# A change to a kernel

A Trainium2 kernel in raw Bass. Each change is traced through the code before it is run; then its result is given, and at the end why.

## The inputs

From the reference program:

~~~python
D_MODEL = 2048
BATCH = 1
SEQ = 256
DEPTH = 1
Q_BLOCK = 128
SWA_HEADS = 8
SWA_KV_HEADS = 2
SWA_HEAD_DIM = 64
SWA_WINDOW = 128
SB_HEADS = 4
SB_HEAD_DIM = 128
NSA_HEADS = 8
NSA_KV_HEADS = 2
NSA_HEAD_DIM = 64
CMP_BLOCK = 32
CMP_STRIDE = 16
CMP_HIDDEN = 256
SEL_BLOCK = 64
SEL_TOPK = 8
NSA_WINDOW = 512
D_FF = -(-8 * D_MODEL // (3 * 256)) * 256
NEG = -1e30
SEL_FORCE = 1e9
RMS_EPS = 1e-6
IN_SPLITS = (
    SWA_HEADS * SWA_HEAD_DIM, SWA_KV_HEADS * SWA_HEAD_DIM, SWA_KV_HEADS * SWA_HEAD_DIM,
    SB_HEADS * SB_HEAD_DIM, SB_HEADS * SB_HEAD_DIM, SB_HEADS * SB_HEAD_DIM,
    NSA_HEADS * NSA_HEAD_DIM,
    NSA_KV_HEADS * NSA_HEAD_DIM, NSA_KV_HEADS * NSA_HEAD_DIM,
    NSA_KV_HEADS * NSA_HEAD_DIM, NSA_KV_HEADS * NSA_HEAD_DIM,
    NSA_KV_HEADS * NSA_HEAD_DIM, NSA_KV_HEADS * NSA_HEAD_DIM,
    3 * NSA_HEADS,
    3 * D_MODEL,
)
N_IN = sum(IN_SPLITS)
kernel_name = "hybrid_swa_stickbreak_nsa_block"
_drawn_inputs = setup_inputs
def setup_inputs(seed: int = 0) -> dict:
    key = jax.random.key(seed)
    ks = jax.random.split(key, 20)
    f32 = jnp.float32
    def nrm(k, shape, fan_in):
        return jax.random.normal(k, shape, f32) * (fan_in ** -0.5)
    def gain(k, shape):
        return 1.0 + 0.02 * jax.random.normal(k, shape, f32)
    cmp_in = CMP_BLOCK * NSA_HEAD_DIM
    w_a = SWA_HEADS * SWA_HEAD_DIM
    w_b = SB_HEADS * SB_HEAD_DIM
    w_c = NSA_HEADS * NSA_HEAD_DIM
    return {
        "x": jax.random.normal(ks[0], (BATCH, SEQ, D_MODEL), f32),
        "norm_mix": gain(ks[1], (DEPTH, D_MODEL)),
        "w_in": nrm(ks[2], (DEPTH, D_MODEL, N_IN), D_MODEL),
        "swa_sinks": 0.5 * jax.random.normal(ks[3], (DEPTH, SWA_HEADS), f32),
        "cmp_pe_k": 0.1 * jax.random.normal(ks[4], (DEPTH, CMP_BLOCK, NSA_HEAD_DIM), f32),
        "cmp_w1_k": nrm(ks[5], (DEPTH, cmp_in, CMP_HIDDEN), cmp_in),
        "cmp_w2_k": nrm(ks[6], (DEPTH, CMP_HIDDEN, NSA_HEAD_DIM), CMP_HIDDEN),
        "cmp_pe_v": 0.1 * jax.random.normal(ks[7], (DEPTH, CMP_BLOCK, NSA_HEAD_DIM), f32),
        "cmp_w1_v": nrm(ks[8], (DEPTH, cmp_in, CMP_HIDDEN), cmp_in),
        "cmp_w2_v": nrm(ks[9], (DEPTH, CMP_HIDDEN, NSA_HEAD_DIM), CMP_HIDDEN),
        "w_branch_swa": nrm(ks[10], (DEPTH, w_a, D_MODEL), w_a),
        "w_branch_sb": nrm(ks[11], (DEPTH, w_b, D_MODEL), w_b),
        "w_branch_nsa": nrm(ks[12], (DEPTH, w_c, D_MODEL), w_c),
        "w_out": nrm(ks[13], (DEPTH, D_MODEL, D_MODEL), D_MODEL),
        "norm_ffn": gain(ks[14], (DEPTH, D_MODEL)),
        "w_gate": nrm(ks[15], (DEPTH, D_MODEL, D_FF), D_MODEL),
        "w_up": nrm(ks[16], (DEPTH, D_MODEL, D_FF), D_MODEL),
        "w_down": nrm(ks[17], (DEPTH, D_FF, D_MODEL), D_FF),
        "norm_final": gain(ks[18], (D_MODEL,)),
    }
def setup_inputs(seed=0):
    import zlib
    import numpy as np
    out = dict(_drawn_inputs(seed))
    spreads = {}
    factors = {'norm_mix': 4.566,
     'swa_sinks': 21.219,
     'cmp_pe_k': 8.0,
     'cmp_pe_v': 2.958,
     'norm_ffn': 4.038,
     'norm_final': 8.078}
    for name, (base, spread) in spreads.items():
        noise = np.random.default_rng([zlib.crc32(name.encode()), seed]).standard_normal(out[name].shape)
        drawn = base * np.exp(spread * noise) if base else spread * noise
        out[name] = jnp.asarray(drawn.astype(out[name].dtype))
    for name, factor in factors.items():
        out[name] = (out[name] * factor).astype(out[name].dtype)
    return out
~~~

## The kernel

This version passes the check below. Parts that the changes do not touch are left out, as marked.

~~~python
from contextlib import ExitStack
import concourse.bass as bass
from concourse import mybir
F32 = mybir.dt.float32
F32R = mybir.dt.float32r
ALU = mybir.AluOpType
ACT = mybir.ActivationFunctionType
AX_X = mybir.AxisListType.X
P = 128
TT = 2
S = TT * P
D = 2048
KD = D // P
W = 512
NC_D = D // W
FF = 5632
KF = FF // P
NC_F = FF // W
HD = 64
HEADS = 8
PAIRS = HEADS // 2
SB_HEADS = 4
N_CMP = 15
NP_CMP = 16
MLP_W = 256
EPS = 1e-6
NEG = -1.0e35
SCALE = 0.125
SB_SCALE = float(128) ** -0.5
QA, KA, VA = 0, 512, 640
QB, KB, VB = 768, 1280, 1792
QC, KCMP, VCMP, KSEL, VSEL, KWIN, VWIN = 2304, 2816, 2944, 3072, 3200, 3328, 3456
GC, NGC = 3584, 24
GATES = 3608
N_PROJ = GATES
WQ = 480
UK = 2
RING = 4
UPC = KD // UK
N_QKV = -(-N_PROJ // WQ)
U_MIX = N_QKV * UPC
U_OUT = U_MIX + 12 * UPC + 12 * 2
U_FFN = U_OUT + NC_D * UPC
LAG = 3
Q4 = W // 2
HALVES = ((0, 6), (6, NC_F))
KH = 4 * max(b - a for a, b in HALVES)
SEVEN = (0, 1, 2, 4, 5, 7)
DOWN_SEVEN = ((1, 4, 6, 9), (1, 4, 7))
DOWN_COLS = ((1, 2, 3), (1, 2))
SIG = 6
LINE = 512
MOVING, STATIONARY = 128, 192
X_PIECES = [(0, W // 2), (W // 2, W)] + [(_c * W, (_c + 1) * W) for _c in range(1, NC_D)]
GATE_COL = [GATES + 2 * D, GATES, GATES + D]
def mix_plan():
    plan, u = [], U_MIX
    for g in range(12):
        plan.append(("gate", g, u))
        u += UPC
        if g >= 5:
            plan.append(("branch", g - 5, u))
            u += 2
    for b in range(7, 12):
        plan.append(("branch", b, u))
        u += 2
    assert u == U_OUT
    return plan
MIX = mix_plan()
CHUNKS = [("qkv", c, c * UPC, UPC) for c in range(N_QKV)]
CHUNKS += [(k, i, u, {"gate": UPC, "branch": 2}[k]) for k, i, u in MIX]
CHUNKS += [("out", c, U_OUT + c * UPC, UPC) for c in range(NC_D)]
Q_FFN = len(CHUNKS)
def ffn_plan():
    plan = []
    for h, (a, b) in enumerate(HALVES):
        for i in range(a, b):
            g, up = ([(what, i, j) for j in range(UPC)] for what in ("gate", "up"))
            plan += g[0:5] if i == a else [last[4], g[0], g[1], g[2], last[5], last[6], last[7], g[3], g[4]]
            plan += [up[0], g[5], g[6], up[1], g[7], up[2], up[3]]
            last = up
        d = [[("down", (h, c), j) for j in range(2 * (b - a))] for c in range(NC_D)]
        plan += [d[0][0], last[4], d[0][1], last[5], d[0][2], last[6], last[7]] + d[0][3:] + d[1] + d[2] + d[3]
    return plan
FFN = ffn_plan()
U_END = U_FFN + len(FFN)
AT = {entry: U_FFN + n for n, entry in enumerate(FFN)}
GATE_END = {AT["gate", i, UPC - 1]: i for i in range(NC_F)}
GATE_END_0 = AT["gate", 0, UPC - 1]
UP_END = {AT["up", i, UPC - 1]: i for i in range(NC_F)}
ACT_T_AT = {AT[("down", (h, 0), 5) if i == b - 1 else ("gate", i + 1, 5)]: i
            for h, (a, b) in enumerate(HALVES) for i in range(a, b)}
ACT_LO_AT = {v if i + 1 in (b for _, b in HALVES) else v + LAG: i for v, i in ACT_T_AT.items()}
KD_H = [2 * (b - a) for a, b in HALVES]
DOWN_END = {AT["down", (h, c), KD_H[h] - 1]: (h, c) for h in range(2) for c in range(NC_D)}
LAST_DOWN = (1, NC_D - 1)
LAST_BANK = 6
def by_sevens(h, c):
    return c in DOWN_COLS[h]
def folded(h, c):
    return sum((g, b) <= (h, c) for g in range(2) for b in DOWN_COLS[g])
def is_seven(u):
    if not U_FFN <= u < U_END:
        return False
    what, i, j = FFN[u - U_FFN]
    if what == "down":
        return by_sevens(*i) and j in DOWN_SEVEN[i[0]]
    return what == "up" and j in SEVEN
SEVENS = [u for u in range(U_FFN, U_END) if is_seven(u)]
N_SEVEN = {u: n for n, u in enumerate(SEVENS)}
DOWN_MID = {AT["down", (h, c), DOWN_SEVEN[h][-1]]: (h, c) for h in range(2) for c in DOWN_COLS[h]}
ACT_SUM_AT = {AT["down", (h, 0), 3 + 2 * n]: (h, n) for h in range(2) for n in range(len(DOWN_SEVEN[h]))}
def act_sums(h, n):
    return h * len(DOWN_SEVEN[0]) + n
def half_of(i):
    return next(h for h, (a, b) in enumerate(HALVES) if a <= i < b)
CHUNK_OF = {}
for _q, (_k, _i, _u, _n) in enumerate(CHUNKS):
    for _j in range(_n):
        CHUNK_OF[_u + _j] = (_q, _j)
MLP_AT = [4, 6]
MLP_PIECE = 4
N_PIECE = KD // MLP_PIECE
BRANCH_END = {i: u + 1 for k, i, u in MIX if k == "branch"}
CMP = 8
N_SOFT = 13
def soft(i):
    if i < CMP:
        return ("sel", "win")[i % 2], i // 2
    return ("cmp", None) if i == CMP else ("swa", i - CMP - 1)
def soft_slot(i):
    return 9 + 3 * i if i <= CMP else 12 + 3 * i
SOFT_AT = {soft_slot(i): i for i in range(N_SOFT)}
PROBS_T_AT = {soft_slot(i) + 5: i for i in range(N_SOFT)}
VALUES_AT = {soft_slot(i) + 6: i for i in range(N_SOFT)}
PREP = [(0, "c", KCMP, 0), (1, "c", VCMP, 1), (2, "q", QC, 0), (3, "q", QC, 1), (4, "k", KSEL, 0), (5, "k", KWIN, 1),
        (34, "q", QA, 0), (35, "q", QA, 1), (36, "k", KA, 0),
        (50, "sq", QB, 0), (51, "sq", QB, 1), (52, "sk", KB, 0), (53, "sk", KB, 1)]
PREP_AT = {p[0]: n for n, p in enumerate(PREP)}
NSA_GATES_SLOT = 3
DVE_OUT = [(NC_D - 1, 0), (0, NC_D - 1)]
ACT_OUT = [(1, 2), (1, 2)]
def stick_slot(h, step):
    return 76 + 6 * h + step
STICK = {}
for _h in range(SB_HEADS):
    for _s in (0, 5, 9):
        STICK.setdefault(stick_slot(_h, _s), []).append((_h, _s))
def merge_T_at(m):
    return BRANCH_END[2 * NC_D + m] + LAG
def out_T_at(m):
    return U_OUT + (m + 1) * UPC - 1 + LAG
def evac_engine(q):
    return "act" if CHUNKS[q][0] == "gate" else "dve"
def evac_count(q):
    return sum(evac_engine(r) == evac_engine(q) for r in range(q + 1))
def width(u):
    return min(WQ, N_PROJ - u // UPC * WQ) if u < U_MIX else W
def landed(u):
    units = range(u % RING, u + 1, RING)
    twice = [v for v in units if v in CHUNK_OF and CHUNKS[CHUNK_OF[v][0]][0] == "branch"
             and CHUNKS[CHUNK_OF[v][0]][1] < 2 * NC_D]
    return 16 * (len(units) + len(twice))
def slope(h):
    return 2.0 ** -(h + 1)
def head(pr, a):
    return pr + PAIRS * a
def build_layer(nc, x_in, norm_mix, w_in, sinks, pe_k, w1_k, w2_k, pe_v, w1_v, w2_v,
                w_br_a, w_br_b, w_br_c, w_out, norm_ffn, w_gate, w_up, w_down, norm_final, out):
    ctx = ExitStack()
    with ctx:
        top = [nc.sbuf_base + (MOVING - nc.sbuf_base) % LINE]
        def at(name, shape, offset, dt=F32):
            return nc.alloc_sbuf_tensor_at(name, [P] + shape, dt, offset=offset)
        def place(name, shape, dt=F32):
            n = 4
            for s in shape:
                n *= s
            n = (n + 31) // 32 * 32
            t = at(name, shape, top[0], dt)
            top[0] += n
            assert top[0] <= nc.sbuf_top, name
            return t
# ... lines 184 to 192 left out
        X = place("x", [TT, D])
        def next_line(phase):
            top[0] += (phase - top[0]) % LINE
# ... lines 196 to 232 left out
        def follow_on(name, shape, dt=F32):
            n = 4
            for d in shape:
                n *= d
            t = at(name, shape, span[0], dt)
            span[0] += n
            assert span[0] <= mid, name
            return t
# ... lines 241 to 248 left out
        t_sum = follow_on("weight_sums", [3, Q4])
        h2S_hi = follow_on("h2_sums_hi", [len(SEVEN), 4, P], F32R)
        h2S_lo = follow_on("h2_sums_lo", [len(SEVEN), 4, P], F32R)
        assert span[0] + 2 * 2 * 16 * P <= mid
        aS = [at("act_sums_%d" % n, [2, 4, P], span[0] + n * 32 * P if n < 2 else low + 8 * KH * S + (n - 2) * 32 * P, F32R)
# ... lines 254 to 265 left out
        blkT = xs[:, 3072:4096].rearrange("p (k m c) -> p k m c", k=KD, m=2)
        sqT = xs[:, 2048:3072].rearrange("p (h s) -> p h s", h=SB_HEADS)
        skT = xs[:, 3072:4096].rearrange("p (h s) -> p h s", h=SB_HEADS)
        rows = sig[:, 0, 0, :].rearrange("p (a c) -> p a c", a=4)
        yacc = merged[:, 0, 0:PAIRS * S].rearrange("p (r s) -> p r s", r=PAIRS)
# ... lines 271 to 274 left out
        s_ln = sc[:, 1, 0, :]
        s_sp = sc[:, 1, 1, :]
        s_arg = pT[:, 0, 0, :]
        s_surv = pT[:, 0, 1, :]
        s_w = pT[:, 1, 0, :]
        bank = [ctx.enter_context(nc.psum_tensor(f"bank{i}", [P, W], F32)) for i in range(8)]
        def sem(name):
            return ctx.enter_context(nc.semaphore(name))
        raw_ready = [sem(f"raw_ready{i}") for i in range(RING)]
        hi_ready = sem("hi_ready")
        first_hi_ready = sem("first_hi_ready")
        lo_ready = sem("lo_ready")
        unit_used = sem("unit_used")
        emptied = {"act": sem("emptied_by_act"), "dve": sem("emptied_by_dve")}
        x_ready = [sem(f"x_ready{i}") for i in range(len(X_PIECES))]
        norm_row_ready = sem("norm_row_ready")
        rows_ready = sem("rows_ready")
        ident_ready = sem("ident_ready")
        gains_full = sem("gains_full")
        gains_ready = sem("gains_ready")
        t_full = sem("transposes_full")
        t_hi = sem("transposed_hi")
        t_lo = sem("transposed_lo")
        squares = sem("squares")
        mean_ready = sem("mean_ready")
        root_ready = sem("root_ready")
        rstd_ready = sem("rstd_ready")
        x_again = sem("x_again")
        consts_ready = sem("consts_ready")
        zeros_ready = sem("zeros_ready")
        w2_ready = sem("w2_ready")
        sinks_ready = sem("sinks_ready")
        prep_full = sem("prep_full")
        prep_done = sem("prep_done")
        q_rows_ready = sem("q_rows_ready")
        nsa_gates = sem("nsa_gates_ready")
        w1_ready = [sem("w1_k_ready"), sem("w1_v_ready")]
        fold_ready = sem("fold_ready")
        sums_full = sem("mlp_sums_full")
        sums_read = sem("mlp_sums_read")
        hidT_full = sem("hiddenT_full")
        hidT_ready = sem("hiddenT_ready")
        mlp_down = sem("mlp_down")
        cmp_ready = sem("compressed_ready")
        scores_full = sem("scores_full")
        scores_sb = sem("scores_masked")
        exps = sem("exps")
        probs = sem("probs")
        probsT_full = sem("probsT_full")
        probsT = sem("probsT")
        values_full = sem("values_full")
        values_read = sem("values_read")
        z_full = sem("stick_z_full")
        z_ready = sem("stick_z_ready")
        z_ln = sem("stick_ln")
# ... lines 330 to 367 left out
        def link(eng, name, ins):
            steps[name] += 1
            ins.then_inc(step_sem[name], 1)
            eng.wait_ge(step_sem[name], steps[name])
        def blocks(w):
            return w.rearrange("(k p) n -> p k n", p=P)
        win_b, wout_b, wg_b, wu_b, wd_b = (blocks(w) for w in (w_in, w_out, w_gate, w_up, w_down))
        br_w = [w_br_c, w_br_a]
        x_b = x_in.rearrange("(t p) d -> p t d", p=P)
        out_b = out.rearrange("(t p) d -> p t d", p=P)
        branch_q = {CHUNKS[q][1]: q for q in range(Q_FFN) if CHUNKS[q][0] == "branch"}
# ... lines 379 to 382 left out
        def _(sp):
            def load(slot, src):
                sp.dma_start(raw[:, slot, :, :], src).then_inc(raw_ready[slot], 16)
            def free(count):
                sp.wait_ge(lo_ready, count)
# ... lines 388 to 410 left out
            def branch_in_pair_order(u, s, j, c):
                src = br_w[s][:, c:c + W].rearrange("(a k p) n -> a p k n", a=2, p=HD)[:, :, UK * j:UK * j + UK, :]
                for a in range(2):
                    sp.dma_start(raw[HD * a:HD * (a + 1), u % RING, :, :], src[a]).then_inc(raw_ready[u % RING], 16)
            def xload(n):
                cols = slice(X_PIECES[n][0], X_PIECES[n][1])
                sp.dma_start(X[:, :, cols], x_b[:, :, cols]).then_inc(x_ready[n], 16)
            for n in range(RING):
                xload(n)
# ... lines 420 to 436 left out
            for u in range(U_FFN, U_END):
                what, i, j = FFN[u - U_FFN]
                free(u - RING + 1)
                if what == "down":
                    k0 = 4 * HALVES[i[0]][0] + UK * j
                    load(u % RING, wd_b[:, k0:k0 + UK, i[1] * W:(i[1] + 1) * W])
# ... lines 443 to 453 left out
        def _(pool):
            def select(t, pattern, base, cm, op, fill):
                return pool.affine_select(out=t, in_=t, compare_op=op, fill=fill, base=base,
                                          pattern=pattern, channel_multiplier=cm)
# ... lines 458 to 484 left out
            select(head_mask[:, :], [[NP_CMP, HEADS]], NP_CMP - 1, -1, ALU.is_ge, 0.0).then_inc(consts_ready, 1)
            for a, src in enumerate((norm_ffn.rearrange("(k p) -> k p", p=P), pe_k.rearrange("(k a) d -> k (a d)", a=2),
                                     pe_v.rearrange("(k a) d -> k (a d)", a=2))):
                pool.dma_start(rows[0:KD, 1 + a, :], src).then_inc(rows_ready, 16)
            w2k_src = w2_k.rearrange("(k p) d -> p k d", p=P)
            pool.dma_start(w2k[:, :, 0, :], w2k_src).then_inc(w2_ready, 16)
            pool.dma_start(w2k[:, :, 1, :], w2k_src).then_inc(w2_ready, 16)
            pool.dma_start(w2v[:, :, :], w2_v.rearrange("(k p) d -> p k d", p=P)).then_inc(w2_ready, 16)
            pool.dma_start(sinkb[:, :], sinks.partition_broadcast(P)).then_inc(sinks_ready, 16)
            pool.wait_ge(t_lo, UPC)
            pool.wait_ge(squares, 2 * NC_D)
            pool.memset(xs[:, 3072:4096], 0.0).then_inc(zeros_ready, 1)
            for n, w in enumerate((w1_k, w1_v)):
                for a in range(N_PIECE):
                    ks = slice(MLP_PIECE * a, MLP_PIECE * (a + 1))
                    pool.wait_ge(unit_used, UPC + 6 * (N_PIECE * n + a))
                    pool.dma_start(w1[n][:, ks, :], blocks(w)[:, ks, :]).then_inc(w1_ready[n], 16)
            for n, col in enumerate((QC, QA)):
                pool.wait_ge(emptied["dve"], -(-KCMP // WQ)) if n == 0 else pool.wait_ge(prep_done, 4)
                for t in range(TT):
                    heads = proj[:, t, col:col + HEADS * HD].rearrange("p (a r d) -> p r a d", a=2, r=PAIRS)
                    last = pool.tensor_copy(q_rows[:, t, :, :, :], heads)
                last.then_inc(q_rows_ready, 1)
            for h in range(SB_HEADS):
                pool.wait_ge(z_sp, h + 1)
                pool.tensor_tensor(s_sp, s_sp, strict[:, :], ALU.mult).then_inc(z_spm, 1)
                pool.wait_ge(z_surv, h + 1)
                if h >= 1:
                    pool.wait_ge(z_val, h)
                pool.tensor_tensor(s_w, s_surv, strict[:, :], ALU.mult).then_inc(z_w, 1)
                if h == SB_HEADS - 1:
                    pool.dma_start(X[:, :, :], x_b).then_inc(x_again, 16)
            pool.wait_ge(unit_used, AT["up", NC_F - 1, UPC - 1] + 1)
            pool.dma_start(gfin[:, :], norm_final.partition_broadcast(P)).then_inc(gfin_ready, 16)
            pool.wait_ge(gfin_ready, 16)
            pool.wait_ge(unit_used, AT["down", LAST_DOWN, 0] + 1)
            for n in range(NC_D - 1):
                pool.wait_ge(squares, 2 * TT * NC_D + TT * (n + 1))
                for t in range(TT):
                    last = pool.tensor_tensor(X[:, t, n * W:(n + 1) * W], X[:, t, n * W:(n + 1) * W],
                                              gfin[:, n * W:(n + 1) * W], ALU.mult)
                last.then_inc(gained, 1)
        @block.tensor
        def _(pe):
            def transpose(dst, src, n=P):
                return pe.transpose(dst, src, ident[0:n, 0:n])
            def products(slot, lhs, pair, first, last, k0, width=W, tiles=tuple(range(TT)), halves=(0, 1), apart=False):
                l_hi, l_lo = lhs
                parts = [(h * Q4, (h + 1) * Q4) for h in halves] if width == W else [(0, width)]
                for k, t, (a, b) in [(k, t, part) for k in range(UK) for t in tiles for part in parts]:
                    moved = apart and t == TT - 1 and a > 0
                    dst = bank[LAST_BANK][:, 0:Q4] if moved else bank[2 * pair + t][:, a:b]
                    x_hi, x_lo = (m[:, k0 + k, t * P:(t + 1) * P] for m in (l_hi, l_lo))
                    w_hi, w_lo = (m[:, slot, k, a:b] for m in (whi, wlo))
                    opening = first and k == 0 and (a == 0 or moved)
                    pe.matmul(dst, x_hi, w_hi, start=opening, stop=False, skip_group_check=True)
                    pe.matmul(dst, x_hi, w_lo, start=False, stop=False, skip_group_check=True)
                    m = pe.matmul(dst, x_lo, w_hi, start=False, stop=last and k == UK - 1, skip_group_check=True)
                return m
            def unit(u, lhs, q, j, n, width=W):
                pe.wait_ge(lo_ready, u + 1)
                m = products(u % RING, lhs, q % 2, j == 0, j == n - 1, UK * j, width)
                m.then_inc(unit_used, 1)
            def pair_free(q):
                if q >= 2:
                    how = evac_engine(q - 2)
                    pe.wait_ge(emptied[how], evac_count(q - 2))
            def straight(u):
# ... lines 553 to 558 left out
                if kind == "branch":
                    s = i // NC_D
                    pe.wait_ge(values_read, (CMP + 1, N_SOFT, N_SOFT + SB_HEADS)[s])
                    lhs = (yT_hi[:, s % 2, :, :], yT_lo[:, s % 2, :, :])
                elif kind == "out":
# ... lines 564 to 571 left out
            def transposes_of_rows(n, b, src):
                for k in range(UK):
                    for t in range(TT):
                        m = transpose(bank[b][:, k * S + t * P:k * S + (t + 1) * P], src[:, t, k * P:(k + 1) * P])
                m.then_inc(t_full, 1)
            def values(i, h, v):
                dst = bank[7][HD * h:HD * (h + 1), :]
                pe.matmul(dst[:, S:2 * S], v[0], pT[:, i % 2, h, 0:S], start=True, stop=False)
                return pe.matmul(dst[:, S + P:2 * S], v[1], pT[:, i % 2, h, S:3 * P], start=False, stop=True)
            def mixer_step(k):
                if k in PREP_AT:
# ... lines 583 to 616 left out
                    m.then_inc(prep_full, 1)
                for n, at_slot in enumerate(MLP_AT):
                    if k == at_slot:
                        pe.wait_ge(prep_done, 2)
# ... lines 621 to 698 left out
                for h, s in STICK.get(k, []):
                    if s == 0:
                        pe.wait_ge(prep_done, len(PREP))
                        if h >= 2:
                            pe.wait_ge(z_ready, h - 1)
# ... lines 704 to 722 left out
            def follow(u):
                mixer_step(u - U_MIX)
                for m in range(NC_D):
                    if u == merge_T_at(m):
                        pe.wait_ge(emptied["dve"], evac_count(branch_q[2 * NC_D + m]))
                        for g in range(2):
# ... lines 729 to 731 left out
                            else:
                                pe.wait_ge(z_ready, SB_HEADS)
                            transposes_of_rows(n, 4 + g, merged[:, :, (4 * m + 2 * g) * P:(4 * m + 2 * g + 2) * P])
                    if u == out_T_at(m):
# ... lines 736 to 742 left out
            def act_transposes(i):
                if i >= 1:
                    pe.wait_ge(aT_lo, 2 * i)
                for t in range(TT):
                    pe.wait_ge(act_full, i * TT + t + 1)
                    for g in range(2):
                        for k in range(UK):
                            m = transpose(bank[4 + g][:, k * S + t * P:k * S + (t + 1) * P],
                                          act_rows[:, t, (2 * g + k) * P:(2 * g + k + 1) * P])
                        if t == TT - 1:
                            m.then_inc(aT_full, 1)
            opened = set()
            def into(i, b, q, lhs, rhs, stop):
                l_hi, l_lo = lhs
                r_hi, r_lo = rhs
                dst = bank[b][:, q * Q4:(q + 1) * Q4]
                pe.matmul(dst, l_hi, r_hi, start=(i, b) not in opened, stop=False, skip_group_check=True)
                opened.add((i, b))
                pe.matmul(dst, l_hi, r_lo, start=False, stop=False, skip_group_check=True)
                return pe.matmul(dst, l_lo, r_hi, start=False, stop=stop, skip_group_check=True)
            def quarters(u, k, c):
                return tuple(m[:, u % RING, k, c * Q4:(c + 1) * Q4] for m in (whi, wlo))
            def block_unit(u, key, lhs, k0, sums, two, three, stop):
                def block(k, t):
                    return tuple(m[:, k0 + k, t * P:(t + 1) * P] for m in lhs)
# ... lines 768 to 775 left out
                def total(r):
                    return tuple(m[:, r, :] for m in sums)
                def extra(r):
                    return tuple(m[:, e, r, :] for m in (ext_hi, ext_lo))
# ... lines 780 to 787 left out
            def up_unit(u, i, j):
                sums = None
                if is_seven(u):
                    n = SEVEN.index(j)
                    if i == 0:
                        pe.wait_ge(h_sum_lo, n + 1)
                    sums = (h2S_hi[:, n, :, :], h2S_lo[:, n, :, :])
                return block_unit(u, ("up", i), (h2T_hi, h2T_lo), UK * j, sums, 2, 3, j == UPC - 1)
            def down_unit(u, h, c, j):
                sums = None
                if is_seven(u):
                    n = DOWN_SEVEN[h].index(j)
                    if c == DOWN_COLS[h][0]:
                        pe.wait_ge(a_sum_lo, act_sums(h, n) + 1)
                    elif n == 0:
                        pe.wait_ge(down_folded, folded(h, c) - 1)
                    sums = (aS[n][:, 0, :, :], aS[n][:, 1, :, :])
                pair = 2 * (c % 2)
                return block_unit(u, ("down", h, c), (actT_hi, actT_lo), UK * j, sums, pair, pair + 1, j == KD_H[h] - 1)
            def ffn_unit(u):
                what, i, j = FFN[u - U_FFN]
                if what == "gate":
# ... lines 810 to 817 left out
                    pe.wait_ge(lo_ready, u + 1)
                    products(u % RING, (h2T_hi, h2T_lo), 0, j == 0, j == UPC - 1, UK * j).then_inc(unit_used, 1)
                elif what == "up":
                    if j == 0 and i == 0:
# ... lines 822 to 827 left out
                    pe.wait_ge(lo_ready, u + 1)
                    up_unit(u, i, j).then_inc(unit_used, 1)
                else:
                    h, c = i
# ... lines 832 to 845 left out
                    if by_sevens(h, c):
                        down_unit(u, h, c, j).then_inc(unit_used, 1)
                        return
                    products(u % RING, (actT_hi, actT_lo), c % 2, j == 0, j == n - 1, UK * j,
                             apart=i == LAST_DOWN).then_inc(unit_used, 1)
            def last_units():
                n = KD_H[1]
                def finishing(t, halves):
                    for j in range(n - RING, n):
                        u = AT["down", LAST_DOWN, j]
                        if t == 0:
                            pe.wait_ge(lo_ready, u + 1)
                        m = products(u % RING, (actT_hi, actT_lo), LAST_DOWN[1] % 2, False, j == n - 1, UK * j,
                                     tiles=(t,), halves=halves, apart=True)
                        if t == TT - 1 and 1 in halves:
                            m.then_inc(unit_used, 1)
                    return m
                finishing(0, (0, 1)).then_inc(tile0_full, 1)
# ... lines 864 to 866 left out
            def warm_up(n):
                for _ in range(n):
                    transpose(bank[7][:, 0:P], ident[:, :])
            warm_up(14)
            def x_transposes(m):
                pe.wait_ge(x_ready[m if m < 2 else m // 2 + 1], 16)
                if m >= 4:
                    pe.wait_ge(t_lo, m - 3)
                transposes_of_rows(m, 4 + m % 4, X[:, :, 2 * m * P:(2 * m + 2) * P])
            def first_pass(x_part, w_part, opening):
                for k in range(UK):
                    for t in range(TT):
                        m = pe.matmul(bank[t][:, 0:WQ], x_part[:, k, t * P:(t + 1) * P], w_part[:, 0, k, 0:WQ],
                                      start=opening and k == 0, stop=False, skip_group_check=True)
                return m
# ... lines 882 to 886 left out
            for u in range(UPC):
                if u == 0:
# ... lines 889 to 895 left out
                    pe.wait_ge(lo_ready, 1)
                    first_pass(hT_hi, wlo, False).then_inc(unit_used, 1)
                else:
                    straight(u)
# ... lines 900 to 907 left out
            with pe.Fori(0, (N_QKV - 2) // 2) as i:
                for c in range(2):
# ... lines 910 to 912 left out
                    for j in range(UPC):
                        u0 = UPC * q0 + j
                        pe.wait_ge(lo_ready, i * (2 * UPC) + (u0 + 1))
                        products(u0 % RING, (hT_hi, hT_lo), q0 % 2, j == 0, j == UPC - 1,
                                 UK * j, WQ).then_inc(unit_used, 1)
            for u in range(U_MIX - UPC, U_FFN):
                straight(u)
# ... lines 920 to 928 left out
        def _(act):
            def split(u):
                s = u % RING
                if u >= RING:
                    act.wait_ge(unit_used, u - RING + 1)
                if is_seven(u):
                    act.wait_ge(w_summed, N_SEVEN[u] + 1)
# ... lines 936 to 939 left out
                if is_seven(u):
                    n = N_SEVEN[u]
                    if n >= 2:
                        act.wait_ge(unit_used, SEVENS[n - 2] + 1)
                    act.activation(ext_hi[:, n % 2, :, :], t_sum[:, :, :], ACT.Copy).then_inc(ext_hi_ready, 1)
            def split_in_loop(u0, rounds, units, cols=W):
                s = u0 % RING
                act.wait_ge(raw_ready[s], rounds * 16 + landed(u0))
                act.wait_ge(unit_used, units + (u0 - RING + 1))
                act.activation(whi[:, s, :, 0:cols], raw[:, s, :, 0:cols], ACT.Copy).then_inc(hi_ready, 1)
            def hi_of_transposed(n, b, dst, gain):
                act.wait_ge(t_full, n + 1)
                src = bank[b][:, :].rearrange("p (k s) -> p k s", k=UK)
                if gain is None:
                    act.activation(dst, src, ACT.Copy).then_inc(t_hi, 1)
                else:
                    for k in range(UK):
                        last = act.activation(dst[:, k, :], src[:, k, :], ACT.Copy, scale=gain[:, k:k + 1])
                    last.then_inc(t_hi, 1)
            def square(t, c, junk, done):
                if done:
                    act.wait_ge(squares, done)
                act.activation(junk[:, :], X[:, t, c * W:(c + 1) * W], ACT.Square,
                               accum_out=sumsq[:, t, c:c + 1]).then_inc(squares, 1)
            def root(n, tiles=slice(0, TT)):
                act.wait_ge(mean_ready, n)
                act.activation(stat[:, 1, tiles], stat[:, 0, tiles], ACT.Sqrt).then_inc(root_ready, 1)
            def gate_silu(v, i):
                act.wait_ge(unit_used, v + 1)
                if i == 0:
                    act.wait_ge(rstd_ready, 2)
                else:
                    act.wait_ge(act_full, i * TT)
                for t in range(TT):
                    last = act.activation(silu[:, t, :], bank[t][:, :], ACT.Silu, scale=rstd[:, t:t + 1])
                last.then_inc(silu_ready, 1)
            def copy_products(v, i):
                act.wait_ge(unit_used, v + 1)
                if i >= 1:
                    act.wait_ge(up_emptied, i)
                if i == HALVES[1][0]:
                    act.wait_ge(down_folded, len(DOWN_COLS[0]))
                act.activation(p_sb[:, :, :].rearrange("p q c -> p (q c)"), bank[6][:, :], ACT.Copy).then_inc(p_copied, 1)
            def copy_down_products(v, h, c):
                act.wait_ge(unit_used, v + 1)
                if c == DOWN_COLS[h][0]:
                    act.wait_ge(a_sum_lo, act_sums(h, len(DOWN_SEVEN[h])))
                else:
                    act.wait_ge(down_folded, folded(h, c) - 1)
                act.activation(p_sb[:, :, :].rearrange("p q c -> p (q c)"), bank[6][:, :], ACT.Copy)\
                   .then_inc(down_copied, 1)
            def hi_of_act_sums(h, n):
                act.wait_ge(a_summed, act_sums(h, n) + 1)
                act.activation(aS[n][:, 0, :, :], a_sum[:, :, :], ACT.Copy).then_inc(a_sum_hi, 1)
            def hi_of_act(i):
                for g in range(2):
                    act.wait_ge(aT_full, 2 * i + g + 1)
                    b0 = 4 * (i - HALVES[half_of(i)][0]) + 2 * g
                    act.activation(actT_hi[:, b0:b0 + 2, :], bank[4 + g][:, :].rearrange("p (k s) -> p k s", k=UK),
                                   ACT.Copy).then_inc(aT_hi, 1)
            def copy_blocks(m, g):
                k0 = 4 * m + 2 * g
                act.wait_ge(t_full, 2 * UPC + 2 * m + g + 1)
                act.wait_ge(h_sum_hi, sum(j < 2 * m + g - 1 for j in SEVEN))
                act.activation(h_sb[:, g, 0, :], bank[4 + g][:, 0:P], ACT.Copy, scale=gainT[:, 1, k0:k0 + 1])
                act.activation(h_sb[:, g, 1, :], bank[4 + g][:, S + P:2 * S], ACT.Copy,
                               scale=gainT[:, 1, k0 + 1:k0 + 2]).then_inc(h_copied, 1)
            def hi_of_sums(n, g):
                act.wait_ge(h_summed, n + 1)
                act.activation(h2S_hi[:, n, :, :], h_sum[:, g, :, :], ACT.Copy).then_inc(h_sum_hi, 1)
            def follow(v):
                q, j = CHUNK_OF.get(v, (0, 0))
                kind, i, _, n = CHUNKS[q]
                if j == n - 1 and kind == "gate":
                    act.wait_ge(unit_used, v + 1)
                    act.wait_ge(rstd_ready, 1)
                    if i >= SIG:
# ... lines 1017 to 1054 left out
            def mixer_step(k):
                if k < 0:
                    return
                if k == NSA_GATES_SLOT:
                    act.wait_ge(emptied["dve"], N_QKV)
                    act.activation(gsig[:, :, :], proj[:, :, GC:GC + NGC], ACT.Sigmoid).then_inc(nsa_gates, 1)
                for n, at_slot in enumerate(MLP_AT):
                    if k == at_slot:
                        act.wait_ge(sums_full, n + 1)
# ... lines 1064 to 1115 left out
            def gains(n, a):
                act.wait_ge(gains_full, n)
                src = bank[2][:, KD * a.start:KD * a.stop].rearrange("p (a k) -> p a k", k=KD)
                act.activation(gainT[:, a, :], src, ACT.Copy).then_inc(gains_ready, 1)
                act.wait_ge(gains_ready, n)
# ... lines 1121 to 1148 left out
            def scale_piece(t, n):
                act.wait_ge(gained, n + 1)
                piece = X[:, t, n * W:(n + 1) * W]
                act.activation(piece, piece, ACT.Copy, scale=rstd[:, t:t + 1]).then_inc(scaled["act"], 1)
# ... lines 1153 to 1156 left out
            for n in ACT_OUT[0]:
                scale_piece(0, n)
            for h, total in enumerate((sumsq[:, 1, c:c + 1], sumsq_end[:, :])):
                act.wait_ge(added, TT * (NC_D + c) + 2 + h)
                act.wait_ge(squares, 2 * TT * NC_D + TT * c + 1 + h)
# ... lines 1162 to 1171 left out
        def _(dve):
            def chain(ins):
                link(dve, "dve", ins)
            def split_unit(slot, count, cols=W):
                dve.wait_ge(hi_ready, count)
                lo, w, hi = (m[:, slot, :, 0:cols] for m in (wlo, raw, whi))
                dve.tensor_tensor(lo, w, hi.bitcast(F32), ALU.subtract).then_inc(lo_ready, 1)
            def sums_of_weights(u):
                n = N_SEVEN[u]
                dve.wait_ge(raw_ready[u % RING], landed(u))
                if n >= 1:
                    dve.wait_ge(ext_ready, n)
                quarter = raw[:, u % RING, :, :].rearrange("p k (c n) -> p (k c) n", c=2)
                chain(dve.tensor_tensor(t_sum[:, 0:2, :], quarter[:, 1:2, :].to_broadcast([P, 2, Q4]), quarter[:, 0:4:3, :],
                                        ALU.subtract))
                chain(dve.tensor_tensor(quarter[:, 1, :], quarter[:, 0, :], t_sum[:, 1, :], ALU.subtract))
                dve.tensor_tensor(t_sum[:, 2, :], quarter[:, 2, :], quarter[:, 1, :], ALU.subtract).then_inc(w_summed, 1)
            def split(u):
                if is_seven(u + 1) and not is_seven(u):
                    sums_of_weights(u + 1)
                split_unit(u % RING, u + 1, width(u))
                if is_seven(u):
                    n = N_SEVEN[u]
                    dve.wait_ge(ext_hi_ready, n + 1)
                    dve.tensor_tensor(ext_lo[:, n % 2, :, :], t_sum[:, :, :], ext_hi[:, n % 2, :, :].bitcast(F32),
                                      ALU.subtract).then_inc(ext_ready, 1)
                if is_seven(u + 1) and is_seven(u):
                    sums_of_weights(u + 1)
            def sums_of_h2(m, g):
                k0 = 4 * m + 2 * g
                gain = [gainT[:, 1, k0 + k:k0 + k + 1] for k in range(UK)]
                dve.wait_ge(h_copied, SEVEN.index(2 * m + g) + 1)
                s1, s2, s3, s4 = (h_sum[:, g, r, :] for r in range(4))
                h11, h22 = (h_sb[:, g, r, :] for r in range(2))
                dve.scalar_tensor_tensor(s3, bank[4 + g][:, P:S], gain[0], h11, ALU.mult, ALU.subtract)
                chain(dve.scalar_tensor_tensor(s1, bank[4 + g][:, P:S], gain[0], h22, ALU.mult, ALU.add))
                chain(dve.tensor_tensor(s2, s1, h11, ALU.subtract))
                dve.scalar_tensor_tensor(s4, bank[4 + g][:, S:S + P], gain[1], s2, ALU.mult,
                                         ALU.subtract).then_inc(h_summed, 1)
            def lo_of_sums(n, g):
                dve.wait_ge(h_sum_hi, n + 1)
                dve.tensor_tensor(h2S_lo[:, n, :, :], h_sum[:, g, :, :], h2S_hi[:, n, :, :].bitcast(F32),
                                  ALU.subtract).then_inc(h_sum_lo, 1)
            def up_rows(v, i):
                dve.wait_ge(unit_used, v + 1)
                dve.wait_ge(p_copied, i + 1)
                if i >= 1:
# ... lines 1219 to 1231 left out
            def sums_of_act(h, n):
                k0 = UK * DOWN_SEVEN[h][n]
                if n >= 2:
                    dve.wait_ge(aT_full, 2 * HALVES[h][1])
# ... lines 1236 to 1244 left out
            def lo_of_act_sums(h, n):
                dve.wait_ge(a_sum_hi, act_sums(h, n) + 1)
                dve.tensor_tensor(aS[n][:, 1, :, :], a_sum[:, :, :], aS[n][:, 0, :, :].bitcast(F32),
                                  ALU.subtract).then_inc(a_sum_lo, 1)
            def quarter_pairs(c):
                blocks = X[:, :, :].rearrange("p t d -> p (t d)").rearrange("p (b n) -> p b n", n=Q4)
                q = 2 * NC_D
                return blocks[:, 2 * c + 1:2 * c + q + 1:q - 1, :], blocks[:, 2 * c:2 * c + q + 2:q + 1, :]
            def fold_down(v, h, c):
                seven = bank[7][:, :].rearrange("p (q c) -> p q c", q=2)
                inner, outer = quarter_pairs(c)
                dve.wait_ge(unit_used, v + 1)
                dve.wait_ge(down_copied, folded(h, c))
                chain(dve.tensor_tensor(u_two[:, :], p_sb[:, 0, :], p_sb[:, 1, :], ALU.add))
                chain(dve.tensor_tensor(u_four[:, :, :], seven, u_two[:, :].unsqueeze(1).to_broadcast([P, 2, Q4]), ALU.add))
                chain(dve.tensor_tensor(p_sb[:, 1, :], seven[:, 0, :], u_four[:, 1, :], ALU.add))
                dve.tensor_tensor(inner, inner, u_four[:, :, :], ALU.add)
                dve.tensor_tensor(outer, outer, p_sb[:, :, :], ALU.add).then_inc(down_folded, 1)
            def lo_of_act(i):
                for g in range(2):
                    dve.wait_ge(aT_hi, 2 * i + g + 1)
                    b0 = 4 * (i - HALVES[half_of(i)][0]) + 2 * g
                    dve.tensor_tensor(actT_lo[:, b0:b0 + 2, :], bank[4 + g][:, :].rearrange("p (k s) -> p k s", k=UK),
                                      actT_hi[:, b0:b0 + 2, :].bitcast(F32), ALU.subtract).then_inc(aT_lo, 1)
            def add_down(v, h, c):
                cols = slice(c * W, (c + 1) * W)
                if (h, c) == LAST_DOWN:
# ... lines 1272 to 1274 left out
                    scale_out(0)
                    for half, src in enumerate((bank[2 * (c % 2) + 1], bank[LAST_BANK])):
                        if half == 0:
                            dve.wait_ge(tile1_half_full, 1)
                        else:
                            dve.wait_ge(unit_used, v + 1)
                        piece = X[:, 1, c * W + half * Q4:c * W + (half + 1) * Q4]
                        dve.tensor_tensor(piece, src[:, 0:Q4], piece, ALU.add).then_inc(added, 1)
# ... lines 1283 to 1291 left out
                if by_sevens(h, c):
                    dve.wait_ge(unit_used, v + 1)
                    dve.wait_ge(down_folded, folded(h, c))
                    for b, quarter in zip((2 * (c % 2), 2 * (c % 2) + 1), quarter_pairs(c)):
# ... lines 1296 to 1298 left out
                for t in range(TT):
                    dve.wait_ge(unit_used, v + 1)
                    dve.tensor_tensor(X[:, t, cols], bank[2 * (c % 2) + t][:, :], X[:, t, cols], ALU.add).then_inc(added, 1)
            def scale_out(t):
                dve.wait_ge(rstd_ready, 3 + t)
                dve.wait_ge(gfin_ready, 16)
                for n in DVE_OUT[t]:
                    piece = X[:, t, n * W:(n + 1) * W]
                    if n == NC_D - 1:
                        last = dve.scalar_tensor_tensor(piece, piece, rstd[:, t:t + 1], gfin[:, D - W:D],
                                                        ALU.mult, ALU.mult)
                    else:
                        dve.wait_ge(gained, n + 1)
                        last = dve.tensor_scalar(piece, piece, rstd[:, t:t + 1], None, ALU.mult)
                    last.then_inc(scaled["dve"], 1)
            def lo_of_transposed(n, b, lo, hi, gain):
                dve.wait_ge(t_hi, n + 1)
                src = bank[b][:, :].rearrange("p (k s) -> p k s", k=UK)
                if gain is None:
                    dve.tensor_tensor(lo, src, hi.bitcast(F32), ALU.subtract).then_inc(t_lo, 1)
                else:
                    for k in range(UK):
                        last = dve.scalar_tensor_tensor(lo[:, k, :], src[:, k, :], gain[:, k:k + 1],
                                                        hi[:, k, :].bitcast(F32), ALU.mult, ALU.subtract)
                    last.then_inc(t_lo, 1)
            def norm(n, done, tiles=slice(0, TT)):
                dve.wait_ge(squares, done)
                total, mean = (stat[:, r, tiles] for r in (2, 0))
                chain(dve.tensor_reduce(out=total, in_=sumsq[:, tiles, :], axis=AX_X, op=ALU.add))
                dve.tensor_scalar(mean, total, 1.0 / D, EPS, ALU.mult, ALU.add).then_inc(mean_ready, 1)
                inverse_root(n, tiles)
            def inverse_root(n, tiles):
                root, y, z = (stat[:, r, tiles] for r in (1, 3, 4))
                dve.wait_ge(root_ready, n)
                chain(dve.reciprocal(y, root))
                for t in range(tiles.start, tiles.stop):
                    y_t = stat[:, 3, t:t + 1]
                    last = dve.scalar_tensor_tensor(stat[:, 4, t:t + 1], y_t, stat[:, 0, t:t + 1], y_t, ALU.mult, ALU.mult)
                chain(last)
                chain(dve.tensor_scalar(z, z, -0.5, 1.5, ALU.mult, ALU.add))
                dve.tensor_tensor(rstd[:, tiles], y, z, ALU.mult).then_inc(rstd_ready, 1)
            def split_y(r, k, src):
                chain(dve.tensor_copy(yT_hi[:, r, k, :], src))
                return dve.tensor_tensor(yT_lo[:, r, k, :], src, yT_hi[:, r, k, :].bitcast(F32), ALU.subtract)
            def empty_projection(pair, cols, w=WQ):
                for t in range(TT):
                    last = dve.tensor_scalar(proj[:, t, cols], bank[2 * pair + t][:, 0:w], rstd[:, t:t + 1], None, ALU.mult)
                last.then_inc(emptied["dve"], 1)
            def follow(v):
                q, j = CHUNK_OF.get(v, (0, 0))
                kind, i, _, n = CHUNKS[q]
                pair = q % 2
                if j == n - 1 and kind == "qkv":
                    dve.wait_ge(unit_used, v + 1)
                    empty_projection(pair, slice(i * WQ, min((i + 1) * WQ, N_PROJ)), width(v))
                if j == n - 1 and kind == "branch":
                    s, c = i // NC_D, i % NC_D
                    dve.wait_ge(unit_used, v + 1)
                    dve.wait_ge(emptied["act"], evac_count(gate_q[i]))
                    cols = slice(c * W, (c + 1) * W)
                    for t in range(TT):
                        dst = merged[:, t, cols] if s == 0 else sig[:, i % SIG, t, :]
                        last = dve.tensor_tensor(dst, bank[2 * pair + t][:, :], sig[:, i % SIG, t, :], ALU.mult)
                    if s > 0:
                        chain(last)
                        last = dve.tensor_tensor(merged[:, :, cols], merged[:, :, cols], sig[:, i % SIG, :, :], ALU.add)
                    last.then_inc(emptied["dve"], 1)
                if j == n - 1 and kind == "out":
                    dve.wait_ge(unit_used, v + 1)
                    dve.wait_ge(x_again, 16)
                    for t in range(TT):
                        last = dve.tensor_tensor(X[:, t, i * W:(i + 1) * W], bank[2 * pair + t][:, :],
                                                 X[:, t, i * W:(i + 1) * W], ALU.add)
                    last.then_inc(emptied["dve"], 1)
                if v in UP_END:
                    up_rows(v, UP_END[v])
                if v in ACT_LO_AT:
                    lo_of_act(ACT_LO_AT[v])
                if v in ACT_SUM_AT:
                    sums_of_act(*ACT_SUM_AT[v])
                if v - 1 in ACT_SUM_AT:
                    lo_of_act_sums(*ACT_SUM_AT[v - 1])
                if v in DOWN_MID:
                    fold_down(v, *DOWN_MID[v])
                if v in DOWN_END:
                    add_down(v, *DOWN_END[v])
                mixer_step(v - U_MIX)
                for m in range(NC_D):
                    for g in range(2):
                        k0 = 4 * m + 2 * g
                        if v == merge_T_at(m):
                            lo_of_transposed(UPC + 2 * m + g, 4 + g, hT_lo[:, k0:k0 + 2, :], hT_hi[:, k0:k0 + 2, :], None)
                        if v == out_T_at(m):
                            lo_of_transposed(2 * UPC + 2 * m + g, 4 + g, h2T_lo[:, k0:k0 + 2, :],
                                             h2T_hi[:, k0:k0 + 2, :], gainT[:, 1, k0:k0 + 2])
                            if 2 * m + g in SEVEN:
                                sums_of_h2(m, g)
# ... lines 1396 to 1421 left out
            def quadrant_sum():
                dve.wait_ge(ident_ready, 1)
                dve.tensor_reduce(out=fold[:, :], in_=ident[:, :].rearrange("p (q c) -> p c q", q=4), axis=AX_X,
                                  op=ALU.add).then_inc(fold_ready, 1)
# ... lines 1426 to 1502 left out
            def mixer_step(k):
# ... lines 1504 to 1507 left out
                if k == 1:
                    quadrant_sum()
                for n, at_slot in enumerate(MLP_AT):
                    if k == at_slot + 4:
                        dve.wait_ge(mlp_down, n + 1)
# ... lines 1513 to 1526 left out
                for h, s in STICK.get(k, []):
# ... lines 1528 to 1537 left out
                    if s == 9:
                        dve.wait_ge(z_val, h + 1)
                        if h == 0:
                            dve.wait_ge(unit_used, BRANCH_END[NC_D - 1] + 1)
                        last = split_y(0, h, bank[7][:, 0:S])
                        last.then_inc(values_read, 1)
# ... lines 1544 to 1565 left out
            with dve.Fori(0, (N_QKV - 2) // 2) as i:
                for c in range(2):
                    for j in range(UPC):
                        u0 = UPC + c * UPC + j
                        split_unit(u0 % RING, i * (2 * UPC) + (u0 + 1), WQ)
                        if j == LAG - 1:
                            dve.wait_ge(unit_used, i * (2 * UPC) + UPC * (1 + c))
                            empty_projection(c, bass.ds(i * (2 * WQ) + c * WQ, WQ))
            dve.wait_ge(consts_ready, 1)
# ... lines 1575 to 1586 left out
_OUT = (1, S, D)
def kernel(x, norm_mix, w_in, swa_sinks, cmp_pe_k, cmp_w1_k, cmp_w2_k, cmp_pe_v, cmp_w1_v, cmp_w2_v,
# ... lines 1589 to 1601 left out
    for name, a in arrays.items():
        ap = nc.dram_tensor(name, a.shape, mybir.dt.from_np(a.dtype), kind="ExternalInput").ap()
        args.append(ap if name == "in_norm_final" else ap[0])
    res = nc.dram_tensor("out", _OUT, F32, kind="ExternalOutput").ap()
# ... lines 1606 to 1609 left out
~~~

## The check

Each version is built for the chip and then run in the instruction-level simulator with its race detector on. The run must end, and the outputs must be finite and agree with the reference within bounds. A version can fail by a data race, a semaphore race, a deadlock, NaN or inf, wrong values, a read of memory that it has not written, or a refusal by the build. The simulator fills memory that was never written with NaN and refuses most reads of bytes that still belong to an earlier tile.

## Change 1, to the kernel above

~~~diff
--- before.py
+++ after.py
@@ -46,7 +46,7 @@
 HALVES = ((0, 6), (6, NC_F))
 KH = 4 * max(b - a for a, b in HALVES)
 SEVEN = (0, 1, 2, 4, 5, 7)
-DOWN_SEVEN = ((1, 4, 6, 9), (1, 4, 7))
+DOWN_SEVEN = ((1, 4, 6, 9), (2, 5, 7))
 DOWN_COLS = ((1, 2, 3), (1, 2))
 SIG = 6
 LINE = 512
@@ -109,7 +109,8 @@
 SEVENS = [u for u in range(U_FFN, U_END) if is_seven(u)]
 N_SEVEN = {u: n for n, u in enumerate(SEVENS)}
 DOWN_MID = {AT["down", (h, c), DOWN_SEVEN[h][-1]]: (h, c) for h in range(2) for c in DOWN_COLS[h]}
-ACT_SUM_AT = {AT["down", (h, 0), 3 + 2 * n]: (h, n) for h in range(2) for n in range(len(DOWN_SEVEN[h]))}
+ACT_SUM_AT = {AT["down", (0, 0), 3 + 2 * n]: (0, n) for n in range(4)}
+ACT_SUM_AT.update({AT["down", (1, c), j]: (1, n) for n, (c, j) in enumerate([(0, 4), (0, 7), (1, 1)])})
 def act_sums(h, n):
     return h * len(DOWN_SEVEN[0]) + n
 def half_of(i):
@@ -512,8 +513,9 @@
                 if h >= 1:
                     pool.wait_ge(z_val, h)
                 pool.tensor_tensor(s_w, s_surv, strict[:, :], ALU.mult).then_inc(z_w, 1)
-                if h == SB_HEADS - 1:
-                    pool.dma_start(X[:, :, :], x_b).then_inc(x_again, 16)
+            for c in range(NC_D):
+                pool.wait_ge(unit_used, U_OUT - UPC + 3 * c)
+                pool.dma_start(X[:, :, c * W:(c + 1) * W], x_b[:, :, c * W:(c + 1) * W]).then_inc(x_again, 16)
             pool.wait_ge(unit_used, AT["up", NC_F - 1, UPC - 1] + 1)
             pool.dma_start(gfin[:, :], norm_final.partition_broadcast(P)).then_inc(gfin_ready, 16)
             pool.wait_ge(gfin_ready, 16)
@@ -1365,7 +1367,7 @@
                     last.then_inc(emptied["dve"], 1)
                 if j == n - 1 and kind == "out":
                     dve.wait_ge(unit_used, v + 1)
-                    dve.wait_ge(x_again, 16)
+                    dve.wait_ge(x_again, 16 * (i + 1))
                     for t in range(TT):
                         last = dve.tensor_tensor(X[:, t, i * W:(i + 1) * W], bank[2 * pair + t][:, :],
                                                  X[:, t, i * W:(i + 1) * W], ALU.add)
~~~

### Trace

1. The diff, in order.
   - `DOWN_SEVEN[1]` becomes (2, 5, 7). This moves which half-1 down units use `aS`, `ext_hi`/`ext_lo` and `t_sum`, and changes `SEVENS`.
   - `ACT_SUM_AT` keeps half 0 at j = 3, 5, 7, 9; half 1 becomes (0,4), (0,7), (1,1). This moves `a_sum`, `a_summed`, `a_sum_hi` and `a_sum_lo`.
   - Pool's single reload of X at the last stick head becomes four column loads, gated by `unit_used`, all incrementing `x_again` by 16.
   - DVE's out evacuation waits `x_again` for 16*(i+1) instead of 16.

2. Indices of the seven units. `HALVES[1]` is (6, 11), so `KD_H[1]` = 10 and j runs 0..9; 2, 5 and 7 are legal. `DOWN_COLS[1]` = (1, 2), so the half still adds six sevens. `DOWN_MID` stays at j = 7, since the last entry is unchanged.

3. Are the activation blocks for these sums ready? With k0 = `UK*j`, they begin at 4, 10 and 14 relative to the half, which are activation chunks 7, 8 and 9. `ACT_LO_AT` puts chunk 9's low part at ("gate", 10, 5) plus 3, before down (1,0),4. For n = 2 the wait is `aT_full` at 22, and chunk 10's transposes sit at (1,0),5, before (1,1),1. `sums_of_act` is partly left out; the printed placement closes the question of the blocks.

4. Do the sums arrive in time without a cycle? PE first uses n = 0 at (1,1),2, with `a_sum_lo` >= `act_sums(1,0)+1` = 5. Its sum follows (1,0),4 and its low part (1,0),5. For n = 1 these are (1,0),7 and (1,0),8, used at (1,1),5. For n = 2 they are (1,1),1 and (1,1),2, used at (1,1),7. Followers lag by three units: the last low part comes after DVE's split of (1,1),5, and that split does not need unit 7. No loop of waits appears.

5. Buffers of those sums. `copy_down_products` for (1,1) still waits `a_sum_lo` for all seven sums, and runs at j = 7. `ext_*` alternates on n % 2 under `act.wait_ge(unit_used, SEVENS[n - 2] + 1)`, and `t_sum` is held by `ext_ready`. Both follow the recomputed `SEVENS`, so the new spacing keeps its guards.

6. Does Pool's new loop deadlock? Its targets are U_OUT-8, -5, -2 and +1. The first DVE use is after unit U_OUT+7, and PE is held by `pair_free` on the first out chunk only at U_OUT+16. All four loads can issue before either. `gfin` is loaded far later. Pool's earlier stick-head waits precede the loop, so the reload only moves later than before, and the destination columns are disjoint.

7. Does `x_again` identify a load? Each load ends in `.then_inc(x_again, 16)`, and no wait on `x_again` stands between the loads on Pool. The gates count PE units, not DMA completion. Load 1 may issue three units after load 0, and load 3 at `unit_used` = U_OUT+1. Nothing shown says load 0 has landed by then.

8. Take the first evacuation, i = 0, v = U_OUT+7. DVE passes `unit_used` >= U_OUT+8 and then needs `x_again` >= 16. All four loads are issued by then, so 64 increments may be outstanding. The Trainium skill's DMA page says a DMA's +1s come from engines that finish independently, and that two DMAs in flight on one semaphore can meet a wait before the earlier has fully landed. Example: 12 from load 0 and 4 from load 1 make 16, while four engines' part of columns 0:512 is still old X. The same holds for 32 at i = 1 and 48 at i = 2; only 64 is unambiguous.

9. Could same-queue order close this? The skill says DMAs through the same engine or queue are not ordered for completion. The original X pieces each used their own `x_ready[n]`; here one semaphore counts four loads. The wait thus admits different increments, and the read of X at `X[:, t, i * W:(i + 1) * W]` is not ordered after its own load.

10. Weighing. The seven-unit changes close by steps 2 to 5, and Pool's ordering by step 6. The remaining fault is structural: the intermediate waits on `x_again` with up to four loads in flight. Timing may make the numbers come out right, since several units pass between issue and use, but a race detector judges by ordering. The forecast is a semaphore race at `x_again`, ahead of any data race on X or wrong values that follows from it.

Verdict before the run: it fails with a semaphore race (chance of passing: 10 in 100).

### Result

The version failed with a semaphore race.

~~~text
SemaphoreRace: DVE (I-15848) waits for semaphore $127 x_again >= 16, which can be met by Pool (I-1247) (incremented it to 16) and also by Pool (I-1253) (incremented it to 64): on hardware the wait may pass after either.
~~~

## Trying a fix

Steps 7 and 8 found it: I-1247, taking `x_again` to 16, is Pool's first column load, I-1253, taking it to 64, its last, and I-15848 is DVE's wait for 16. Pool must await each load before issuing the next; this needs no new semaphore.

~~~diff
--- before.py
+++ after.py
@@ -517,4 +517,5 @@
                 pool.wait_ge(unit_used, U_OUT - UPC + 3 * c)
                 pool.dma_start(X[:, :, c * W:(c + 1) * W], x_b[:, :, c * W:(c + 1) * W]).then_inc(x_again, 16)
+                pool.wait_ge(x_again, 16 * (c + 1))
             pool.wait_ge(unit_used, AT["up", NC_F - 1, UPC - 1] + 1)
             pool.dma_start(gfin[:, :], norm_final.partition_broadcast(P)).then_inc(gfin_ready, 16)
~~~

Each later load's increments are now ordered after those that DVE's wait for 16, 32 or 48 counts, so no wait can be met early. Pool waits only on its own loads, which depend on nothing after them, so no cycle arises. What remains is a hidden second fault: the moved half-1 sums may meet another use of `a_sum` or `aS` in left-out lines. The printed waits make that unlikely. Chance of passing: 83 in 100.

The patched version passed the check.

The pass confirms that the added wait closes the race; the patched version was not run on a chip. It cures the fault and gives up the overlap of the four loads. Its last wait, for 64, is not needed against the race: no column load follows it, and Pool's next load, of `gfin`, counts on `gfin_ready`. "Pool must await each load" is too strong: a semaphore per load, as in `x_ready[n]`, would also serve.

## Why change 1 failed

An increment that a wait did not count is harmless when it is ordered after the wait, or after the increments that the wait counted. The gates on `unit_used` gave neither order: they count units up to U_OUT, and DVE first waits on `x_again` after unit U_OUT+7, so no counted unit waits for these loads. The unchanged kernel had one DMA on `x_again`, so 16 was its full count. On a chip, a wait that passes early can let DVE read columns whose load has not fully landed, or let that load land over DVE's sum.

The trace in hindsight. The verdict before the run was right, by the right cause. Step 8 decided it, with step 7 supplying the missing wait between the loads. One false clause stands in step 8: "All four loads are issued by then". `unit_used` at U_OUT+8 shows only that Pool's last gate, U_OUT+1, is met; nothing printed orders Pool's issue before DVE's wait. The arithmetic needs only that the loads may be in flight together. Step 3 leaned partly on `sums_of_act`, whose lines are partly left out. The patched version keeps the new `DOWN_SEVEN` and `ACT_SUM_AT`, so the doubts of steps 2 to 5 are settled for the check, as is the deadlock question of step 6.

To carry over. When one DMA is split into several that keep its semaphore, with waits raised to multiples of 16, check for each wait that every DMA it does not count is issued either after that wait has passed or after the DMAs it counts have landed. A gate on the progress of an engine gives neither order unless that progress itself depends, directly or through another engine, on that wait or on those DMAs having landed.
